# A change to a kernel

A Trainium2 kernel in raw Bass. Each change is traced through the code before it is run; then its result is given, and at the end why.

## The inputs

From the reference program:

~~~python
D_MODEL = 1024
BATCH = 1
SEQ = 512
DEPTH = 2
DEC_BATCH = 8
DEC_SEQ = 8
PAST_LEN = 512
PAGE_SIZE = 128
HEAD_DIM = 64
ML_HEADS = 4
RW_HEADS = 4
NSA_HEADS = 8
NSA_KV_HEADS = 2
NSA_GROUP = NSA_HEADS // NSA_KV_HEADS
ML_WIDTH = ML_HEADS * HEAD_DIM
RW_WIDTH = RW_HEADS * HEAD_DIM
NSA_WIDTH = NSA_HEADS * HEAD_DIM
KV_WIDTH = NSA_KV_HEADS * HEAD_DIM
MIX_WIDTH = ML_WIDTH + RW_WIDTH + NSA_WIDTH
ML_CHUNK = 64
ML_CONV = 4
ML_NORM_EPS = 1e-6
RW_LORA_W = 64
RW_LORA_A = 64
RW_LORA_G = 128
RW_GN_EPS = 64e-5
CMP_LEN = 32
CMP_STRIDE = 16
CMP_HID = 128
SEL_BLOCK = 64
SEL_TOPN = 8
WINDOW = 512
Q_BLOCK = 64
ROPE_THETA = 10000.0
D_FF = 2816
N_EXPERTS = 8
TOP_K = 2
D_EXP = 1408
RMS_EPS = 1e-6
NEG = -1e30
SEL_NEG = -1e9
FORCE_BONUS = 1e3
ML_COLS = 4 * ML_WIDTH + 2 * ML_HEADS
RW_COLS = 3 * RW_WIDTH + RW_LORA_W + RW_LORA_A + RW_LORA_G
NSA_COLS = NSA_WIDTH + 6 * KV_WIDTH + 3 * NSA_HEADS
N_IN = ML_COLS + RW_COLS + NSA_COLS
~~~

The reference program's inputs, by name, type and shape:

~~~text
x_prompt: float32 [1, 512, 1024]
x_sample: float32 [8, 8, 1024]
cache_nsa_kv: float32 [2, 40, 128, 4, 2, 64]
cache_win_kv: float32 [2, 8, 512, 2, 2, 64]
state_mlstm_C: float32 [2, 8, 4, 64, 64]
state_mlstm_n: float32 [2, 8, 4, 64]
state_mlstm_m: float32 [2, 8, 4]
state_mlstm_conv: float32 [2, 8, 3, 512]
state_rwkv_S: float32 [2, 8, 4, 64, 64]
state_rwkv_shift: float32 [2, 8, 1024]
page_table: int32 [8, 4]
norm_mix_w: float32 [2, 1024]
w_in: float32 [2, 1024, 3360]
ml_conv_w: float32 [2, 4, 512]
ml_conv_b: float32 [2, 512]
ml_b_i: float32 [2, 4]
ml_b_f: float32 [2, 4]
ml_norm_w: float32 [2, 256]
rw_mu: float32 [2, 1024]
rw_w0: float32 [2, 256]
rw_w2: float32 [2, 64, 256]
rw_a0: float32 [2, 256]
rw_a2: float32 [2, 64, 256]
rw_g2: float32 [2, 128, 256]
rw_k_k: float32 [2, 256]
rw_k_a: float32 [2, 256]
rw_r_k: float32 [2, 4, 64]
rw_ln_w: float32 [2, 256]
rw_ln_b: float32 [2, 256]
nsa_cmp_pos: float32 [2, 2, 32, 64]
nsa_cmp_w1: float32 [2, 2, 2048, 128]
nsa_cmp_w2: float32 [2, 2, 128, 64]
w_out: float32 [2, 1024, 1024]
norm_ffn_w: float32 [2, 1024]
ffn_w1: float32 [1, 1024, 2816]
ffn_w3: float32 [1, 1024, 2816]
ffn_w2: float32 [1, 2816, 1024]
moe_router: float32 [1, 1024, 8]
moe_w1: float32 [1, 8, 1024, 1408]
moe_w3: float32 [1, 8, 1024, 1408]
moe_w2: float32 [1, 8, 1408, 1024]
norm_final_w: float32 [1024]
~~~

## The kernel

This version passes the check below. Parts that the changes do not touch are left out, as marked.

~~~python
from contextlib import ExitStack
import numpy as np
import concourse.bass as bass
from concourse import mybir
F32 = mybir.dt.float32
F32R = mybir.dt.float32r
I32 = mybir.dt.int32
ALU = mybir.AluOpType
ACT = mybir.ActivationFunctionType
AX = mybir.AxisListType
P = 128
D = 1024
KD = D // P
SEQ = 512
NB = 8
TS = 8
NS_TOK = NB * TS
T = SEQ + NS_TOK
HALF = T // 2
PT = SEQ // P
TILES = [(i * P, P) for i in range(PT)] + [(SEQ, NS_TOK)]
# ... lines 22 to 24 left out
HD = 64
CMP = 31
STRIDE = 16
CLEN = 32
NBLK = 9
FC = 11
NEG = -1e30
SCALE = HD ** -0.5
CQ, CK, CV, CO = 0, 2, 4, 6
CR, CWA, CRK, CRV, CG = 8, 10, 11, 13, 15
CNQ, CCK, CCV, CSK, CSV, CWK, CWV, CGATE = 16, 20, 21, 22, 23, 24, 25, 26
# ... lines 36 to 38 left out
for _name, _w in (("nmix", 8), ("nffn", 8), ("convw", 16), ("convb", 4), ("mu", 8), ("w0", 2), ("a0", 2),
                  ("kk", 2), ("ka", 2), ("rk", 2), ("lnw", 2), ("lnb", 2), ("mlw", 2), ("gb", 1), ("flag", 1),
# ... lines 41 to 45 left out
def tables():
    c = {}
    i = np.arange(P)
    c["ident"] = np.eye(P)
    c["ones"] = np.ones((P, P))
    c["onesbd"] = (i[:, None] // HD == i[None, :] // HD) * 1.0
    rot = np.zeros((P, P))
    for o in (0, HD):
        for d in range(HD // 2):
            rot[o + d + HD // 2, o + d] = -1.0
            rot[o + d, o + d + HD // 2] = 1.0
    c["rot"] = rot
    pos = np.concatenate([np.arange(SEQ), np.tile(PAST + np.arange(TS), NB)]).astype(np.float32)
    half = HD // 2
# ... lines 60 to 65 left out
    c["tri"] = np.where(i[None, :] <= i[:, None], 0.0, NEG)
    c["mlp"] = np.where(up, 0.0, NEG)
    c["mls"] = np.where(up & seg, 0.0, NEG)
    st = i[:, None] < i[None, :]
    c["rwp"] = np.concatenate([st, up], 1) * 1.0
    c["rws"] = np.concatenate([(st & seg)[:, :64], (up & seg)[:, :64]], 1) * 1.0
# ... lines 72 to 74 left out
        m = ((i[:, None] // (2 * b) == i[None, :] // (2 * b)) & (i[:, None] // b % 2 == 0)
             & (i[None, :] // b % 2 == 1))
        lev.append(m.T if k else m)
    c["lev"] = np.concatenate(lev, 1) * 1.0
    c["bd"] = np.tile(c["onesbd"], (1, 2))
    b65 = np.repeat(np.arange(2), 65)
    c["bd65"] = np.tile((i[:, None] // HD == b65[None, :]) * 1.0, (1, 2))
    t64 = np.arange(64)
# ... lines 83 to 88 stand in the diff
    rb, rt = r // 32, r % TS
    col = np.arange(64)
    new = [((col[None, :] // TS == rb[:, None] + 4 * q) & (col[None, :] % TS <= rt[:, None])) for q in range(2)]
    c["newm"] = np.where(np.concatenate(new, 1), 0.0, NEG)
    c["winm"] = np.where(np.arange(8)[None, :] > rt[:, None], 0.0, NEG)
    c["same"] = ((rb[:, None] == rb[None, :]) & (rt[:, None] == rt[None, :])) * 1.0
    cs, ss = np.arange(CMP) * STRIDE, np.arange(NBLK) * HD
    ov = np.clip(np.minimum(cs[:, None] + CLEN, ss[None, :] + HD) - np.maximum(cs[:, None], ss[None, :]), 0, None)
# ... lines 97 to 100 left out
    for j in range(2):
        s = np.zeros((4, P))
        s[2 * j, :HD] = 1.0
        s[2 * j + 1, HD:] = 1.0
# ... lines 105 to 110 left out
def table_layout():
    at, col = {}, 0
    for k, v in tables().items():
        at[k] = (col, v.shape[0], v.shape[1])
        col += v.shape[1]
    return at, col
# ... lines 117 to 120 left out
class Chain:
    def __init__(self, eng, sem):
        self.eng, self.sem, self.n = eng, sem, 0
    def __call__(self, ins, *signals):
# ... lines 125 to 127 left out
        for s in signals:
            self.eng.sem_inc(s, 1)
class Space:
    def __init__(self, buf, start, end):
        self.buf, self.at, self.end = buf, start, end
    def take(self, *dims):
        n = int(np.prod(dims))
        assert self.at + n <= self.end, (self.at, n, self.end)
        v = self.buf[:, self.at:self.at + n]
        self.at += n
        if len(dims) == 2:
            v = v.rearrange("p (a b) -> p a b", b=dims[1])
        elif len(dims) == 3:
            v = v.rearrange("p (a b c) -> p a b c", b=dims[1], c=dims[2])
        elif len(dims) == 4:
            v = v.rearrange("p (a b c d) -> p a b c d", b=dims[1], c=dims[2], d=dims[3])
        return v
def build(nc, A):
    with ExitStack() as ctx:
        sems = {}
        FIRST = ("mix_norm", "proj_", "w_in_", "conv_", "shift_", "f_", "exp_args", "m_rows", "rows_", "m_out", "ml_",
# ... lines 149 to 151 left out
        def S(name):
            if name not in sems:
                part = name.startswith(FIRST)
                if part or name.startswith(SECOND):
                    if used[part] == len(shared):
                        shared.append(ctx.enter_context(nc.semaphore(f"part_{len(shared)}")))
                    sems[name] = shared[used[part]]
                    used[part] += 1
                else:
                    sems[name] = ctx.enter_context(nc.semaphore(name))
            return sems[name]
        def sb(name, cols):
            return ctx.enter_context(nc.sbuf_tensor(name, [P, cols], F32))
        ARENA = 21000
        place, at_ = {}, 2560 // 4
        for name, n_ in (("tab", TAB_W), ("x", KD * T), ("n", KD * T), ("cols", NCH * T), ("small", 1400),
                         ("h", 5 * 2 * 256), ("arena", ARENA), ("page", NB * PAGES)):
            place[name] = at_
            at_ += -(-n_ // 8) * 8
        def put_at(name, n_, at, dt=F32, rows=P):
            return nc.alloc_sbuf_tensor_at(name, [rows, n_], dt, offset=4 * at)
# ... lines 173 to 178 left out
        arena = put_at("arena", ARENA, place["arena"])
# ... lines 180 to 183 left out
        xl_buf = put_at("xl_buf", KD * T, place["arena"] + XL_AT, F32R)
        whl_buf = put_at("whl_buf", 6 * UNIT, place["arena"] + 3 * UNIT, F32R)
# ... lines 186 to 188 left out
        ps_buf = ctx.enter_context(nc.psum_tensor("ps_buf", [P, 8, 512], F32))
        def tb(name, rows=None, lo=0):
            c, r, w = TAB[name]
            return tab[lo:(rows or r), c:c + w]
        ident = tb("ident")
# ... lines 194 to 199 left out
        cols = cols_buf[:, :].rearrange("p (k t) -> p k t", t=T)
        HB = h_buf[:, :].rearrange("p (m i c) -> p m i c", m=2, i=5)
        sm = Space(small, 0, 1400)
        vec = sm.take(NV)
        state_in = sm.take(ST_W)
        state_out = sm.take(OUT_W)
        m0_in = sm.take(NB)
        nfin = sm.take(8)
        n64 = sm.take(40)
        n64b = sm.take(40)
        decb = sm.take(2, 12)
        posb = sm.take(4)
        omka = sm.take(2)
        router = sm.take(8, 8)
        prod = sm.take(2, 12)
        midp = sm.take(2, 4)
        gates = sm.take(5, 24)
        sgate = sm.take(2, 2, 3)
        stat = sm.take(4, 4)
        impz = sm.take(9)
        imps = sm.take(9)
        kbias = sm.take(8)
# ... lines 222 to 227 stand in the diff
        def bank(i, n=512, rows=P):
            return ps_buf[0:rows, i, 0:n]
        sync = nc.sync
        hsp = Space(h_buf, 0, 2560)
        rstd = hsp.take(T)
        ntmp = hsp.take(3, T)
        squares = cols_buf[:, 0:KD * T].rearrange("p (k t) -> p k t", t=T)
        split_v = split_buf[:, :].rearrange("p (k t) -> p k t", t=T)
        sp1 = Space(arena, 3 * UNIT + 2 * 2 * KD * P, XL_AT)
# ... lines 237 to 242 left out
        sp2 = Space(arena, 0, ARENA)
        R = sp2.take(12, T)
        G = sp2.take(T)
        GT = sp2.take(5, P)
# ... lines 247 to 257 left out
        sp3 = Space(arena, 0, ARENA)
# ... lines 259 to 282 left out
        kmask = cols_buf[:, 2048:2560].rearrange("p (b t) -> p b t", b=NB)
        umask = cols_buf[:, 0:1024].rearrange("p (b c) -> p b c", b=NB)
        vmask = cols_buf[:, 1024:2048].rearrange("p (b c) -> p b c", b=NB)
        hsq = tk_flat[:, 0:2560].rearrange("p (g d) -> p g d", d=HD)
        def kr(j, i, which, n, lo=0, hi=P):
            o = 2 * TILES[i][0] + which * n
            return KR[lo:hi, j, o:o + n]
        sp4 = Space(arena, 0, ARENA)
# ... lines 291 to 311 stand in the diff
        sg = sp6.take(2, T)
        combE = sp6.take(T)
        cTe = sp6.take(T)
        cT = sp6.take(T)
        lg = sp6.take(5, 8)
        lw = sp6.take(8, 40)
        htmp = Space(cols_buf, 2 * FC * T, NCH * T).take(2, T)
        def raw(slot, nk):
            return arena[:, slot * UNIT:slot * UNIT + nk * P]
# ... lines 321 to 323 left out
        def split_hi(a, slot, rslot, nk, size, *sig):
            a(nc.scalar.copy(part(slot, 0, nk, size), raw(rslot, nk)), *sig)
        def split_lo(g, slot, rslot, nk, size, *sig):
            g(nc.gpsimd.tensor_tensor(part(slot, 1, nk, size), raw(rslot, nk), part(slot, 0, nk, size).bitcast(F32),
                                      ALU.subtract), *sig)
        def two(b, rows=P):
            return ps_buf[0:rows, b:b + 2, 0:HALF]
        def halves(v):
            return v.rearrange("p (a t) -> p a t", a=2)
# ... lines 333 to 337 left out
        def unit_products(slot, nk, size, xh, xl, b, before=None):
            wh = part(slot, 0, nk, size).rearrange("p (k c) -> p k c", c=P)
            wl = part(slot, 1, nk, size).rearrange("p (k c) -> p k c", c=P)
            for k in range(nk):
                if before:
                    before(k)
                for n_, (w, m) in enumerate(((wh, xh), (wh, xl), (wl, xh))):
                    f_, l_ = k == 0 and n_ == 0, k == nk - 1 and n_ == 2
                    last = wide(b, w[:, k, :], m[:, k, :], f_, l_)
# ... lines 347 to 352 left out
        def norm_act(a, tag, rs, final=False):
# ... lines 354 to 358 left out
            if not final:
                for k in range(KD):
                    ac.wait_ge(S(tag + "_scaled"), k + 1)
                    a(ac.copy(XH[:, k, :], ntmp[:, k % 3, :]), S(tag + "_hi"))
        def norm_pe(tag):
            for k in range(KD):
                nc.tensor.wait_ge(S(tag + "_squares"), k + 1)
                last = wide(0, tb("ones"), squares[:, k, :], k == 0, k == KD - 1)
            last.then_inc(S(tag + "_sum"), 1)
        def norm_dve(v, tag, rs, w, final=False):
            ve = nc.vector
            ve.wait_ge(S(tag + "_sum"), 1)
            v(ve.tensor_scalar(halves(rs), two(0), 1.0 / D, 1e-6, ALU.mult, ALU.add), S(tag + "_mean"))
            ve.wait_ge(S(tag + "_root"), 1)
            v(ve.reciprocal(rs, rs))
            for k in range(KD + 1):
                if k < KD:
                    dst = hmix[:, k, :] if final else ntmp[:, k % 3, :]
                    v(ve.scalar_tensor_tensor(dst, x[:, k, :], w(k), rs, ALU.mult, ALU.mult),
                      S(tag + ("_done" if final else "_scaled")))
                if k and not final:
                    ve.wait_ge(S(tag + "_hi"), k)
                    v(ve.tensor_tensor(XL[:, k - 1, :], ntmp[:, (k - 1) % 3, :], XH[:, k - 1, :].bitcast(F32), ALU.subtract),
# ... lines 382 to 397 left out
        def proj_pe():
            for c in range(NCH):
                nc.tensor.wait_ge(S("proj_split"), c + 1)
                if c >= 3:
                    nc.tensor.wait_ge(S("proj_out"), c - 2)
# ... lines 403 to 406 left out
        def proj_act(a):
            for c in range(2):
                proj_hi(a, c)
            for c in range(NCH):
# ... lines 411 to 413 left out
                b = 2 + 2 * (c % 3)
                rest = SEQ - HALF
                s64 = ps_buf[:, b + 1, rest:HALF].rearrange("p (b t) -> p b t", t=TS)
                if c < 4 or 8 <= c < 16:
                    pad, k, h = (qkpad, c, 3) if c < 4 else (rwpad, c - 8, 1)
                    a(nc.scalar.copy(pad[:, k, h:h + HALF], bank(b, HALF)))
                    a(nc.scalar.copy(pad[:, k, h + HALF:h + SEQ], bank(b + 1, rest)))
# ... lines 421 to 426 stand in the diff
            for c in range(4):
                a(nc.scalar.activation(cols[:, c, :], cols[:, c, :], ACT.Silu))
                if c >= 2:
                    a(nc.scalar.mul(cols[:, c, :], cols[:, c, :], SCALE))
        def proj_dve(v):
            ve = nc.vector
            v(ve.memset(qkpad[:, :, 0:3], 0.0))
# ... lines 434 to 443 left out
            for c in range(4):
                ve.wait_ge(S("proj_out"), c + 1)
# ... lines 446 to 453 left out
            for c in range(8):
                ve.wait_ge(S("proj_out"), 8 + c + 1)
                for y, pad in both(8 + c):
                    n = SEQ if pad is pad_p else TS
                    now = pad(rwpad, c, 1, 1, n)
                    v(ve.tensor_tensor(y, pad(rwpad, c, 1, 0, n), now, ALU.subtract))
# ... lines 460 to 463 left out
        def onehot(h, n):
            return ident[0:4, h:h + 1].to_broadcast([4, n])
        def pairsel(j):
            return tb(f"pair{j}")
        RF, RL, RB, RM, RP, RU, RI, RD1, RD0, RT = range(10)
        def rows_dve(v):
# ... lines 470 to 484 left out
            v(ve.scalar_tensor_tensor(r(RL), r(RF), 0.0, r(RL), ALU.min, ALU.subtract))
            v(ve.tensor_tensor_scan(r(RB), tb("reset", 4), r(RL), 0.0, ALU.mult, ALU.add))
# ... lines 487 to 489 left out
            v(ve.tensor_tensor(r(RD0), r(RL), tb("kill", 4), ALU.add))
            v(ve.tensor_tensor_scan(r(RM), r(RD0), r(RD1), 0.0, ALU.add, ALU.max), S("m_rows"))
            v(ve.memset(r(RP, 0, P), 0.0))
            v(ve.tensor_copy(til(RP, P, SEQ), R[0:4, RM, P - 1:SEQ - P:P].unsqueeze(2).to_broadcast([4, PT - 1, P])))
            v(ve.tensor_copy(seg(RP), m0_in[0:4, :].unsqueeze(2).to_broadcast([4, NB, TS])))
            v(ve.tensor_tensor(r(RU), r(RB), r(RM), ALU.subtract))
            v(ve.tensor_tensor(r(RI), r(RU), r(RP), ALU.add))
            v(ve.tensor_tensor(G[0:4, :], ig, r(RB), ALU.subtract))
# ... lines 498 to 501 left out
            v(ve.tensor_tensor(til(RT), G[0:4, 0:SEQ].rearrange("p (c t) -> p c t", t=P),
                               seg12[0:4, 0, 0:4].unsqueeze(2).to_broadcast([4, 4, P]), ALU.add))
            v(ve.tensor_tensor(seg(RT), G[0:4, SEQ:T].rearrange("p (b t) -> p b t", t=TS),
                               seg12[0:4, 0, 4:12].unsqueeze(2).to_broadcast([4, NB, TS]), ALU.add), S("exp_args"))
# ... lines 506 to 520 left out
        def ml_pe():
# ... lines 522 to 535 left out
            for i, (t0, n) in enumerate(TILES):
                mask = tb("mlp" if n == P else "mls", n)[:, 0:n]
# ... lines 538 to 584 left out
        def ml_act(a):
            ac = nc.scalar
            for i, (t0, n) in enumerate(TILES):
                ac.wait_ge(S("ml_logd"), i + 1)
                ac.wait_ge(S("ml_kv_out"), 5)
                for h in range(4):
                    idx = (h % 2) * 2 + h // 2
                    a(ac.activation(DT[0:n, idx * n:idx * n + n], ps_buf[0:n, 0, h * n:h * n + n], ACT.Exp,
                                    bias=GT[0:n, i, h:h + 1]))
                ac.sem_inc(S("ml_D"), 1)
                if i < 4:
                    ac.wait_ge(S("ml_h"), i + 1)
        def ml_dve(v):
# ... lines 598 to 616 left out
            for i, (t0, n) in enumerate(TILES):
# ... lines 618 to 644 left out
                else:
# ... lines 646 to 654 left out
                    ve.sem_inc(S("ml_final"), 1)
# ... lines 656 to 687 left out
        def rwprep_act(a):
# ... lines 689 to 702 left out
            ac.sem_inc(S("rw_g_out"), 1)
# ... lines 704 to 708 left out
            ac.sem_inc(S("rw_kk_len"), 1)
# ... lines 710 to 715 left out
        def rwprep_dve(v):
            ve = nc.vector
            for j in range(2):
                v(ve.tensor_scalar(rkk[:, j, :], cols[:, CRK + j, :], V("kk", j), None, ALU.mult))
# ... lines 720 to 733 left out
            ve.sem_inc(S("rw_rk"), 1)
# ... lines 735 to 743 left out
            ve.sem_inc(S("rw_cum"), 1)
# ... lines 745 to 775 left out
        def rw_pe():
            pe = nc.tensor
            rounds = [0, 0]
            for group in RW_GROUPS:
                for s_, i in enumerate(group):
                    t0, n = TILES[i]
                    if s_:
                        pe.wait_ge(S("rw_tile" if group[0] else "rw_rows_out"), group[0] or len(TILES))
                    for b, m, sig in ((0, nbt, "rw_prods"), (2, kht, "rw_prods2")):
                        for h in range(4):
                            j, f = h // 2, h % 2
                            lo, hi = 64 * f, 64 * f + 64
# ... lines 788 to 816 left out
        def rw_tile_pe(i, s_):
            pe = nc.tensor
            t0, n = TILES[i]
# ... lines 820 to 876 left out
        def rw_dve(v):
# ... lines 878 to 880 left out
            for group in RW_GROUPS:
                n, L = TILES[group[0]][1], levels(group[0])
                mask = tb("rwp" if n == P else "rws", n)[:, 0:2 * n].unsqueeze(1).to_broadcast([n, 2, 2 * n])
# ... lines 884 to 923 left out
                ve.sem_inc(S("rw_inv"), 1)
# ... lines 925 to 928 left out
        def rw_tile_dve(v, i):
            ve = nc.vector
            t0, n = TILES[i]
# ... lines 932 to 954 left out
            if i == 4:
                for j in range(2):
# ... lines 957 to 961 left out
                    ve.sem_inc(S("rw_umask"), 1)
                ve.wait_ge(S("rw_add"), 2)
                for j in range(2):
# ... lines 965 to 967 left out
                    v(ve.tensor_tensor(S0s[:, j], S0s[:, j], prod[:, j, 4:12].unsqueeze(2).to_broadcast([P, NB, P]), ALU.mult))
                ve.sem_inc(S("rw_final"), 1)
        def hn_dve(v):
            ve = nc.vector
            hb = h_buf[:, :].rearrange("p (g d) -> p g d", d=HD)
            v(ve.tensor_reduce(n64, hb, AX.X, ALU.add))
            v(ve.tensor_scalar(n64, n64, 1.0 / HD, None, ALU.mult))
            v(ve.tensor_tensor(hb, hb, n64.unsqueeze(2).to_broadcast([P, 40, HD]), ALU.subtract))
            v(ve.tensor_tensor(hsq, hb, hb, ALU.mult))
            v(ve.tensor_reduce(n64b, hsq, AX.X, ALU.add))
            v(ve.tensor_scalar(n64b[:, 0:20], n64b[:, 0:20], 1.0 / HD, 1e-6, ALU.mult, ALU.add))
            v(ve.tensor_scalar(n64b[:, 20:40], n64b[:, 20:40], 1.0 / HD, 64e-5, ALU.mult, ALU.add), S("hn_var"))
            ve.wait_ge(S("hn_root"), 1)
            v(ve.reciprocal(n64b, n64b))
            v(ve.tensor_tensor(hb, hb, n64b.unsqueeze(2).to_broadcast([P, 40, HD]), ALU.mult), S("hn_done"))
            for m in range(2):
                for j in range(2):
                    ve.wait_ge(S("hn_T"), 2 * m + j + 1)
                    for a0, b0 in ((0, SEQ), (SEQ, T)):
                        b = bank(2 * (2 * m + j) + (a0 > 0), b0 - a0)
# ... lines 988 to 997 left out
        def hn_pe():
            pe = nc.tensor
            pe.wait_ge(S("hn_done"), 1)
            for m in range(2):
                for j in range(2):
                    for i, (t0, n) in enumerate(TILES):
                        b = 2 * (2 * m + j)
                        o = ps_buf[:, b, t0:t0 + n] if i < 4 else ps_buf[:, b + 1, 0:n]
                        last = pe.transpose(o, HB[0:n, m, i, P * j:P * j + P], ident[0:n, 0:n])
                    last.then_inc(S("hn_T"), 1)
        ROPED = [(CNQ, 0), (CNQ + 1, 1), (CNQ + 2, 2), (CNQ + 3, 3), (CSK, None), (CWK, None)]
        def cmp_pe():
            pe = nc.tensor
            for r_, (c, _) in enumerate(ROPED):
                if r_ >= 2:
                    pe.wait_ge(S("rope_out"), r_ - 1)
                b = 2 * (r_ % 2)
                wide(b, tb("rot"), cols[:, c, :]).then_inc(S("rope_rot"), 1)
            pe.wait_ge(S("rope_out"), 6)
            for w, c in enumerate((CSV, CWV)):
                for i, (t0, n) in enumerate(TILES):
                    o = ps_buf[0:n, 2 * w, i * P:i * P + P] if i < 4 else ps_buf[0:n, 2 * w + 1, 0:P]
                    last = pe.transpose(o, cols[:, c, t0:t0 + n], ident)
            last.then_inc(S("at_vrows"), 1)
            pe.wait_ge(S("at_gspread"), 4)
            for q in range(2):
                last = pe.matmul(ps_buf[:, 4, 24 * q:24 * q + 24], rtmp[64:88, P * q:P * q + P], ident[64:88, 64:88], start=True, stop=True)
# ... lines 1025 to 1027 left out
            for j in range(2):
# ... lines 1029 to 1032 left out
                for g in range(2):
                    lo = 64 * g
                    u = 2 * j + g
                    for p_ in range(CLEN):
                        pe.matmul(bank(2 * u, 9 * CMP), cw1[lo:lo + 64, p_, :],
                                  ckb[lo:lo + 64, :, j, p_:p_ + STRIDE * (CMP - 1) + 1:STRIDE],
                                  start=p_ == 0, stop=p_ == CLEN - 1)
                        last = pe.matmul(bank(2 * u + 1, 1), cw1[lo:lo + 64, p_, :],
                                         vec[lo:lo + 64, VEC["cpos"] + 32 * j + p_:VEC["cpos"] + 32 * j + p_ + 1],
                                         start=p_ == 0, stop=p_ == CLEN - 1)
                    last.then_inc(S("cmp_hid"), 1)
            pe.wait_ge(S("cmp_silu"), 4)
# ... lines 1045 to 1053 stand in the diff
            a(ac.activation(cols[64:88, CGATE, :], cols[64:88, CGATE, :], ACT.Sigmoid), S("at_gsig"))
            ac.wait_ge(S("cmp_bias"), 4)
            for u in range(4):
                a(ac.activation(hid[:, u, :], bank(2 * u, 9 * CMP), ACT.Silu, bias=posb[:, u:u + 1]), S("cmp_silu"))
        def cmp_dve(v):
            ve = nc.vector
            for r_, (c, q) in enumerate(ROPED):
                ve.wait_ge(S("rope_rot"), r_ + 1)
                b = 2 * (r_ % 2)
                dst = cols[:, c, :] if q is None else qrot[:, q, :]
# ... lines 1064 to 1069 stand in the diff
                                 cols[64:88, CGATE, SEQ:T].rearrange("p (b t) -> p b t", t=TS)), S("at_gspread"))
            for j in range(2):
                v(ve.tensor_copy(ckb[:, 8, j, :], cols[:, CCK + j, 0:SEQ]), S("cmp_in"))
            for w, src in ((0, None), (1, qrot)):
                for i in range(4):
                    s_ = cols[:, CNQ + i, SEQ:T] if src is None else qrot[:, i, SEQ:T]
                    dst = qrs[:, w, :].rearrange("p (b i t) -> p b i t", i=4, t=TS)[:, :, i, :]
                    v(ve.tensor_copy(dst, s_.rearrange("p (b t) -> p b t", t=TS)))
            ve.wait_ge(S("at_vrows"), 1)
            for w, dst in enumerate((svt, wvt)):
                v(ve.tensor_copy(dst[:, 0:4, :], bank(2 * w).rearrange("p (i c) -> p i c", i=4)))
                v(ve.tensor_copy(dst[0:64, 4, :], ps_buf[0:64, 2 * w + 1, 0:P]))
            ve.wait_ge(S("at_gates"), 1)
            for q in range(2):
                v(ve.tensor_tensor(sg24, ps_buf[:, 4, 24 * q:24 * q + 24], tb("rowi"), ALU.mult))
                v(ve.tensor_reduce(sgate[:, q, :, :], sg24.rearrange("p (g i k) -> p g k i", g=2, i=4), AX.X, ALU.add),
                  *([S("at_rows_out")] if q else []))
            for u in range(4):
                ve.wait_ge(S("cmp_hid"), u + 1)
# ... lines 1089 to 1209 stand in the diff
        SU = [(q, g) for q in range(2) for g in range(2)]
        def sa_pe():
            pe = nc.tensor
            for u, (q, g) in enumerate(SU):
                lo = 64 * g
                qc = slice(128 * q, 128 * q + 128)
                if g == 0:
                    for b in range(4):
# ... lines 1218 to 1221 left out
                for b in range(4):
                    last = pe.matmul(ps_buf[32 * b:32 * b + 32, 0, 0:CMP], qrs[lo:lo + 64, 0, 128 * q + 32 * b:128 * q + 32 * b + 32],
                                     ckT[lo:lo + 64, CMP * (4 * q + b):CMP * (4 * q + b) + CMP], start=True, stop=True)
                last.then_inc(S("sa_scores"), 1)
                pe.wait_ge(S("sa_p"), 3 * u + 1)
                pe.transpose(ps_buf[0:CMP, 2, 0:P], Sb[:, 0, 0:CMP], ident).then_inc(S("sa_T"), 1)
                pe.wait_ge(S("sa_PT"), 3 * u + 1)
                for b in range(4):
                    pe.matmul(ps_buf[32 * b:32 * b + 32, 4, 0:64], PTb[0:CMP, 0, 0, 32 * b:32 * b + 32],
                              cvt[0:CMP, 4 * q + b, g, :], start=True, stop=True)
                pe.matmul(bank(5, 9), PTb[0:CMP, 0, 0, :], tb("ov"), start=True, stop=True).then_inc(S("sa_pv"), 1)
                pe.wait_ge(S("sa_imp1"), u + 1)
                pe.matmul(bank(5, 9), tb("same"), impz, start=True, stop=True).then_inc(S("sa_imp"), 1)
                for br in (1, 2):
                    kq, kc = (skq, CSK) if br == 1 else (wkq, CWK)
                    vq, vt = (svq, svt) if br == 1 else (wvq, wvt)
                    pe.wait_ge(S("sa_acc"), 3 * u + br)
                    for b in range(4):
                        pe.matmul(ps_buf[32 * b:32 * b + 32, 0, 0:512], qrs[lo:lo + 64, 1, 128 * q + 32 * b:128 * q + 32 * b + 32],
                                  kq[lo:lo + 64, b, :], start=True, stop=True)
                    pe.matmul(bank(1, 64), qrs[lo:lo + 64, 1, qc], cols[lo:lo + 64, kc, SEQ:T], start=True,
                              stop=True).then_inc(S("sa_scores"), 1)
                    pe.wait_ge(S("sa_p"), 3 * u + br + 1)
                    for c in range(4):
                        pe.transpose(ps_buf[:, 2, P * c:P * c + P], Sb[:, 0, P * c:P * c + P], ident)
                    pe.transpose(ps_buf[0:64, 3, 0:P], Sb[:, 0, SEQ:T], ident).then_inc(S("sa_T"), 1)
                    pe.wait_ge(S("sa_PT"), 3 * u + br + 1)
                    for b in range(4):
                        o = ps_buf[32 * b:32 * b + 32, 4, 0:64]
                        r_ = slice(32 * b, 32 * b + 32)
                        for c in range(4):
                            pe.matmul(o, PTb[:, 0, c, r_], vq[:, b, c, lo:lo + 64], start=c == 0, stop=False)
                        last = pe.matmul(o, PTb[0:64, 0, 4, r_], vt[0:64, 4, lo:lo + 64], start=False, stop=True)
                    last.then_inc(S("sa_pv"), 1)
            pe.wait_ge(S("sa_unit"), 4)
            for q in range(2):
                last = pe.transpose(ps_buf[:, 6, P * q:P * q + P], osamp[:, q, :], ident)
            last.then_inc(S("sa_oT"), 1)
        def sa_act(a):
            ac = nc.scalar
            for u in range(4):
                for br in range(3):
# ... lines 1264 to 1270 stand in the diff
                        a(ac.copy(PTb[0:CMP, 0, 0, :], ps_buf[0:CMP, 2, 0:P]), S("sa_PT"))
                    else:
                        a(ac.copy(PTb[:, 0, 0:4, :], bank(2).rearrange("p (c t) -> p c t", t=P)))
                        a(ac.copy(PTb[0:64, 0, 4, :], ps_buf[0:64, 3, 0:P]), S("sa_PT"))
        def sa_dve(v):
            ve = nc.vector
            st = stat[:, 0, :]
            v(ve.memset(kbias, 0.0))
            for u, (q, g) in enumerate(SU):
                for br in range(3):
                    ve.wait_ge(S("sa_scores"), 3 * u + br + 1)
                    if br == 0:
                        src = bank(0, CMP)
                    else:
                        src = Sb[:, 0, :]
                        if br == 1:
                            v(ve.tensor_tensor(Sb[:, 0, 0:512].rearrange("p (s k) -> p s k", s=8),
                                               bank(0).rearrange("p (s k) -> p s k", s=8),
                                               kbias.unsqueeze(2).to_broadcast([P, 8, HD]), ALU.add))
                        else:
# ... lines 1291 to 1298 stand in the diff
                        v(ve.tensor_scalar(Sb[:, 0, 0:CMP], Sb[:, 0, 0:CMP], st[:, 3:4], None, ALU.mult), S("sa_p"))
                    else:
                        v(ve.tensor_tensor(st[:, 3:4], st[:, 3:4], sgate[:, q, g, br:br + 1], ALU.mult), S("sa_p"))
                    ve.wait_ge(S("sa_pv"), 3 * u + br + 1)
                    o = osamp[:, q, 64 * g:64 * g + 64]
                    if br == 0:
                        v(ve.tensor_scalar(o, bank(4, 64), sgate[:, q, g, 0:1], None, ALU.mult))
                        v(ve.tensor_copy(impz, bank(5, 9)), S("sa_imp1"))
                        ve.wait_ge(S("sa_imp"), u + 1)
                        v(ve.tensor_copy(imps, bank(5, 9)))
                        v(ve.tensor_reduce(iw[:, 6:7], imps[:, 1:7], AX.X, ALU.min))
                        v(ve.tensor_scalar(iw[:, 0:6], imps[:, 1:7], iw[:, 6:7], None, ALU.is_equal))
                        v(ve.tensor_tensor(iw[:, 0:6], iw[:, 0:6], tb("rank")[:, 0:6], ALU.mult))
                        v(ve.tensor_reduce(iw[:, 6:7], iw[:, 0:6], AX.X, ALU.max))
                        v(ve.tensor_scalar(kbias[:, 1:7], tb("rank")[:, 0:6], iw[:, 6:7], NEG, ALU.is_equal, ALU.mult))
                        ve.sem_inc(S("sa_acc"), 1)
                    else:
                        v(ve.scalar_tensor_tensor(o, bank(4, 64), st[:, 3:4], o, ALU.mult, ALU.add), S("sa_acc"),
                          *([S("sa_unit")] if br == 2 else []))
# ... lines 1318 to 1328 left out
        def wo_act(a):
            for k in range(KD):
                if k >= 2:
                    nc.scalar.wait_ge(S("wo_x"), k - 1)
                a(nc.scalar.copy(split_v[:, k % 2, :], hmix[:, k, :]), S("wo_x_hi"))
# ... lines 1334 to 1355 left out
        def wo_dve(v):
            ve = nc.vector
            for k in range(KD):
                ve.wait_ge(S("wo_x_hi"), k + 1)
                v(ve.tensor_tensor(XL[:, k, :], hmix[:, k, :], split_v[:, k % 2, :].bitcast(F32), ALU.subtract))
                v(ve.tensor_copy(XH[:, k, :], split_v[:, k % 2, :].bitcast(F32)), S("wo_x"))
            for c in range(KD):
                ve.wait_ge(S("wo_done"), c + 1)
                b = 2 * (c % 3)
                v(ve.tensor_tensor(halves(x[:, c, :]), halves(x[:, c, :]), two(b), ALU.add), S("wo_out"))
        def rt_pe():
            pe = nc.tensor
            pe.wait_ge(S("ffn_norm_done"), KD)
            for i, (t0, n) in enumerate(TILES):
                for k in range(KD):
                    for w, m in ((0, XH), (1, XL)):
                        last = pe.matmul(ps_buf[0:n, 2, 8 * i:8 * i + 8], m[:, k, t0:t0 + n].bitcast(F32),
# ... lines 1373 to 1375 left out
            for i, (t0, n) in enumerate(TILES):
                o = ps_buf[0:8, 3, t0:t0 + n] if i < 4 else ps_buf[0:8, 4, 0:n]
                last = pe.transpose(o, lw[0:n, 0, 8 * i:8 * i + 8], ident[0:n, 0:n])
# ... lines 1379 to 1420 left out
        def ex_sp(e):
            for u in range(NUN):
                sync.wait_ge(S("g_raw_free"), e * NUN + (u + 1))
                src = A["w13"][e * 2 * FC + u] if u < 2 * FC else A["w2"][e * KD + (u - 2 * FC)]
                sync.dma_start(raw(u % 3, nk_of(u)), src).then_inc(S(f"g_raw_in_{u % 3}"), 16)
# ... lines 1426 to 1440 left out
        def ex_pe(e):
            pe = nc.tensor
            for u in range(NUN):
                pe.wait_ge(S("g_w_ready"), e * NUN + (u + 1))
                if u < 2 * FC:
# ... lines 1446 to 1452 left out
                    if u == 1:
                        pe.wait_ge(S("g_gate_row"), e + 1)
                        wide(6, tb("ones")[0:8, :], cTe[0:8, :]).then_inc(S("g_gate"), 1)
# ... lines 1456 to 1482 left out
        def iteration_ends(eng, tag):
            eng.drain().then_inc(S(tag + "_arrived"), 1)
            eng.wait_ge(S(tag + "_go"), 1)
            eng.sem_inc(S(tag + "_left"), 1)
        def clear(tag):
# ... lines 1488 to 1501 left out
            sync.sem_inc(S(tag + "_go"), 1)
# ... lines 1503 to 1507 left out
        with nc.Block() as block:
            @block.vector
            def _(eng):
# ... lines 1511 to 1514 left out
                eng.sem_inc(S("g_out_free"), FREE_OUT)
                eng.sem_inc(S("g_h"), 2)
# ... lines 1517 to 1548 left out
            def _(eng):
# ... lines 1550 to 1579 left out
            def _(eng):
# ... lines 1581 to 1590 left out
            def _(eng):
                eng.wait_ge(S("g_in"), 80)
                eng.sem_inc(S("g_unit_done"), FREE_PARTS)
# ... lines 1594 to 1619 left out
            def _(eng):
# ... lines 1621 to 1625 left out
                eng.sem_inc(S("g_raw_free"), FREE_RAW)
                with eng.Fori(0, DEPTH) as l:
                    one = lambda name, k: A[name][bass.ds(k, 1)]
                    def ld(dst, name, k, sem):
                        eng.dma_start(dst, A[name][k]).then_inc(S(sem), 16)
# ... lines 1631 to 1668 left out
                    eng.dma_start(A["o_wkv"][l], cols[:, CWK:CWK + 2, :]).then_inc(S("kv_outs"), 16)
# ... lines 1670 to 1712 left out
def pack(inp):
# ... lines 1714 to 1716 left out
    at, w = table_layout()
# ... lines 1718 to 1726 left out
    cols = np.array(in_columns())
# ... lines 1728 to 1795 left out
def unpack(r):
# ... lines 1797 to 1817 left out
    st = r["o_state"]
# ... lines 1819 to 1827 left out
    return tuple(np.ascontiguousarray(a) for a in out)
def kernel(**inputs):
# ... lines 1830 to 1833 left out
    A = {}
    for name, a in arrays.items():
        A[name] = nc.dram_tensor("d_" + name, a.shape, mybir.dt.from_np(a.dtype), kind="ExternalInput").ap()
    for name, shape in OUTS.items():
        A[name] = nc.dram_tensor("d_" + name, shape, F32, kind="ExternalOutput").ap()
# ... lines 1839 to 1841 left out
~~~

## The check

Each version is built for the chip and then run in the instruction-level simulator with its race detector on. The run must end, and the outputs must be finite and agree with the reference within bounds. A version can fail by a data race, a semaphore race, a deadlock, NaN or inf, wrong values, a read of memory that it has not written, or a refusal by the build. The simulator fills memory that was never written with NaN and refuses most reads of bytes that still belong to an earlier tile. The race detector takes semaphore waits and drains, with what follows from them, as order. Queue order serves between TensorE's matmuls and transposes, except in the row-tile case below; on another engine it does not order a compute instruction's write after an earlier compute instruction's read, whatever the distance. It also counts as data races, when nothing orders them, two engines on one PSUM bank and 32-partition quadrant, reads included; two matmuls from different row tiles of one tiling mode into one bank and quadrant; and two Pool instructions in which different Q7 cores both read or both write the same 16 partitions, the cores being counted from each operand's start partition. A wait on an engine's compute instruction covers its earlier compute instructions. Most reads of SBUF or PSUM bytes last written under another tensor's name are refused, padding included.

## Change 1, to the kernel above

~~~diff
--- before.py
+++ after.py
@@ -83,6 +83,7 @@
     c["segbt"] = np.tile((np.arange(NB)[:, None] == t64[None, :] // TS).reshape(1, -1), (P, 1)) * 1.0
     c["segsb"] = (i[:, None] // TS == np.arange(NB)[None, :]) * 1.0
     cm = (np.arange(CMP) * STRIDE + CLEN - 1)[None, None, :] <= (np.arange(PT)[None, :, None] * P + i[:, None, None])
+    cm = np.concatenate([cm, np.zeros((P, PT, 1), bool)], 2)
     c["cm1"] = cm.reshape(P, -1) * 1.0
     c["cma"] = np.where(cm, 0.0, NEG).reshape(P, -1)
     r = i
@@ -222,6 +223,10 @@
         iw = sm.take(8)
         sg24 = sm.take(24)
         ups = sm.take(2, 4)
+        sums = sm.take(2, 3, 8)
+        cmax = sm.take(8)
+        wbr = sm.take(8)
+        assert sm.at <= 1400
         def V(name, k=0, lo=0, hi=P):
             c = VEC[name] + k
             return vec[lo:hi, c:c + 1]
@@ -291,21 +296,23 @@
         ckb = sp4.take(9, 2, 512)
         cw1 = sp4.take(CLEN, P)
         hid = sp4.take(4, 9 * CMP)
-        ckT = sp4.take(9 * CMP)
-        cvt = sp4.take(9, 2, HD)
+        ckT = sp4.take(9 * CMP + 1)
+        cvt = sp4.take(8, 2, HD)
+        cvbd = sp4.take(2, 4 * HD)
         cw2 = sp4.take(2, HD)
         qrs = sp4.take(2, NB * 32)
         svt = sp4.take(5, P)
         wvt = sp4.take(5, P)
         rtmp = sp4.take(T)
         osamp = sp4.take(2, P)
-        sp5 = Space(arena, 0, 9 * 1024 + 4096)
+        sp5 = Space(arena, 0, 9 * 1024 + 4096 + 4 * 9 * CMP)
         skq = sp5.take(4, 512)
         wkq = sp5.take(4, 512)
         svq = sp5.take(4, PAGES, P)
         wvq = sp5.take(4, 4, P)
-        Sb = sp5.take(2, T)
-        PTb = sp5.take(2, 5, P)
+        Sb = sp5.take(3, T)
+        PTb = sp5.take(3, 5, P)
+        obr = sp5.take(8, HD)
         oacc = sp5.take(4, 4, P)
         qrot = Space(cols_buf, 0, 4 * T).take(4, T)
         sp6 = Space(arena, 9 * UNIT, XL_AT)
@@ -421,6 +428,8 @@
                     a(nc.scalar.copy(pad_s(pad, k, h, h), s64), S("proj_out"))
                 elif c == CGATE:
                     a(nc.scalar.activation(halves(cols[:, c, :]), two(b), ACT.Identity, bias=V("gb")), S("proj_out"))
+                elif CNQ <= c < CNQ + 4:
+                    a(nc.scalar.mul(halves(cols[:, c, :]), two(b), SCALE), S("proj_out"))
                 else:
                     a(nc.scalar.copy(halves(cols[:, c, :]), two(b)), S("proj_out"))
             nc.scalar.wait_ge(S("conv_done"), 4)
@@ -1045,9 +1054,12 @@
             pe.wait_ge(S("cw2_in"), 16)
             for g in range(2):
                 pe.matmul(ps_buf[64 * g:64 * g + 64, g, 0:9 * CMP], cw2[:, 0, :], hid[:, g, :], start=True, stop=True)
-                for s_ in range(9):
-                    o = ps_buf[0:CMP, 2 + 2 * g, 64 * s_:64 * s_ + 64] if s_ < 8 else ps_buf[0:CMP, 3 + 2 * g, 0:64]
-                    last = pe.matmul(o, hid[:, 2 + g, CMP * s_:CMP * s_ + CMP], cw2[:, 1, :], start=True, stop=True)
+                for s_ in range(8):
+                    pe.matmul(ps_buf[0:CMP, 2 + g, 64 * s_:64 * s_ + 64], hid[:, 2 + g, CMP * s_:CMP * s_ + CMP],
+                              cw2[:, 1, :], start=True, stop=True)
+                for h in range(4):
+                    last = pe.matmul(ps_buf[32 * h:32 * h + CMP, 4 + g, 0:64], hid[:, 2 + g, CMP * 8:CMP * 9],
+                                     cw2[:, 1, :], start=True, stop=True)
             last.then_inc(S("cmp_kv"), 1)
         def cmp_act(a):
             ac = nc.scalar
@@ -1064,6 +1076,8 @@
                 v(ve.tensor_tensor(halves(rtmp), two(b), halves(tb("sin")), ALU.mult))
                 v(ve.tensor_tensor(dst, cols[:, c, :], tb("cos"), ALU.mult))
                 v(ve.tensor_tensor(dst, dst, rtmp, ALU.add), S("rope_out"))
+            v(ve.memset(cvbd, 0.0))
+            v(ve.memset(ckT[:, 9 * CMP:], 0.0))
             ve.wait_ge(S("at_gsig"), 1)
             for i in range(4):
                 v(ve.tensor_copy(rtmp[64:88, 0:256].rearrange("p (b i t) -> p b i t", i=4, t=TS)[:, :, i, :],
@@ -1089,121 +1103,142 @@
                 v(ve.tensor_copy(posb[:, u:u + 1], bank(2 * u + 1, 1)), S("cmp_bias"))
             ve.wait_ge(S("cmp_kv"), 1)
             for g in range(2):
-                v(ve.tensor_copy(ckT[64 * g:64 * g + 64, :], ps_buf[64 * g:64 * g + 64, g, 0:9 * CMP]))
-                v(ve.tensor_copy(cvt[0:CMP, 0:8, g, :], ps_buf[0:CMP, 2 + 2 * g, :].rearrange("p (s d) -> p s d", s=8)))
-                v(ve.tensor_copy(cvt[0:CMP, 8, g, :], ps_buf[0:CMP, 3 + 2 * g, 0:64]))
-        UNITS = [(i, h, g, br) for i in range(PT) for h in range(4) for g in range(2) for br in range(3)]
+                v(ve.tensor_copy(ckT[64 * g:64 * g + 64, 0:9 * CMP], ps_buf[64 * g:64 * g + 64, g, 0:9 * CMP]))
+                v(ve.tensor_copy(cvt[0:CMP, :, g, :], ps_buf[0:CMP, 2 + g, :].rearrange("p (s d) -> p s d", s=8)))
+                for h in range(4):
+                    r_ = slice(32 * h, 32 * h + CMP)
+                    v(ve.tensor_copy(cvbd[r_, g, 64 * h:64 * h + 64], ps_buf[r_, 4 + g, 0:64]))
+        UNITS = [(i, br, g, h) for i in range(PT) for br in range(3) for g in range(2) for h in range(4)
+                 if br or (g, h) == (0, 0)]
         NU = len(UNITS)
+        TILE_NU = NU // PT
         def width(u):
-            i, h, g, br = UNITS[u]
-            return CMP if br == 0 else P * (i + 1)
+            i, br, g, h = UNITS[u]
+            return P * (i + 1) if br else 8 * 32
+        def ends_branch(u):
+            return 0 <= u < NU and (u == NU - 1 or UNITS[u + 1][1] != UNITS[u][1])
         def at_pe():
             pe = nc.tensor
             def scores(u):
-                i, h, g, br = UNITS[u]
-                lo, t0, n = 64 * g, P * i, width(u)
-                if u >= 2:
-                    pe.wait_ge(S("at_exp"), u - 1)
-                q = (cols[lo:lo + 64, CNQ + h, t0:t0 + P] if br == 0 else qrot[lo:lo + 64, h, t0:t0 + P])
+                i, br, g, h = UNITS[u]
+                t0, n, b = P * i, width(u), u % 3
+                if u >= 3:
+                    pe.wait_ge(S("at_exp"), u - 2)
                 if br == 0:
-                    kk = ckT[lo:lo + 64, 8 * CMP:9 * CMP]
-                    mask = tb("cma")[:, CMP * i:CMP * i + CMP]
+                    for m in range(8):
+                        lo, h = 64 * (m // 4), m % 4
+                        last = pe.matmul(ps_buf[:, b, 32 * m:32 * m + 32], cols[lo:lo + 64, CNQ + h, t0:t0 + P],
+                                         ckT[lo:lo + 64, 8 * CMP:9 * CMP + 1], start=True, stop=True)
                 else:
-                    kk = cols[lo:lo + 64, CSK if br == 1 else CWK, 0:n]
-                    mask = tb("tri")
-                pe.matmul(bank(u % 2, n), q, kk, start=True, stop=False)
-                m = mask.shape[1]
-                pe.matmul(ps_buf[:, u % 2, n - m:n], ident, mask, start=False, stop=True).then_inc(S("at_scores"), 1)
+                    lo = 64 * g
+                    pe.matmul(bank(b, n), qrot[lo:lo + 64, h, t0:t0 + P], cols[lo:lo + 64, CSK if br == 1 else CWK, 0:n],
+                              start=True, stop=False)
+                    last = pe.matmul(ps_buf[:, b, n - P:n], ident, tb("tri"), start=False, stop=True)
+                last.then_inc(S("at_scores"), 1)
             def turn(u):
-                i, h, g, br = UNITS[u]
-                n = width(u)
-                pe.wait_ge(S("at_ready"), u + 1)
+                i, br, g, h = UNITS[u]
+                if br == 0:
+                    pe.wait_ge(S("at_seen"), i + 1)
+                else:
+                    pe.wait_ge(S("at_exp"), u + 1)
                 if u >= 2:
                     pe.wait_ge(S("at_PT"), u - 1)
-                for c in range((n + P - 1) // P):
-                    w = min(P, n - P * c)
-                    last = pe.transpose(ps_buf[0:w, 2 + u % 2, P * c:P * c + P], Sb[:, u % 2, P * c:P * c + w], ident)
+                for c in range(width(u) // P):
+                    last = pe.transpose(ps_buf[:, 3 + u % 2, P * c:P * c + P], Sb[:, u % 3, P * c:P * c + P], ident)
                 last.then_inc(S("at_T"), 1)
             def weigh(u):
-                i, h, g, br = UNITS[u]
-                n = width(u)
+                i, br, g, h = UNITS[u]
                 pe.wait_ge(S("at_PT"), u + 1)
-                if u >= 2:
-                    pe.wait_ge(S("at_acc"), u - 1)
-                cs = (n + P - 1) // P
-                for c in range(cs):
-                    w = min(P, n - P * c)
-                    val = cvt[0:CMP, 8, g, :] if br == 0 else (svt if br == 1 else wvt)[:, c, 64 * g:64 * g + 64]
-                    last = pe.matmul(bank(4 + u % 2, 64), PTb[0:w, u % 2, c, :], val, start=c == 0, stop=c == cs - 1)
+                if i and (br == 0 or (g, h) == (0, 0)):
+                    pe.wait_ge(S("at_acc"), 3 * (i - 1) + br + 1)
+                if br == 0:
+                    for g in range(2):
+                        last = pe.matmul(ps_buf[:, 5, 256 * g:256 * g + 256], PTb[:, u % 3, g, :], cvbd[:, g, :],
+                                         start=True, stop=True)
+                else:
+                    o = ps_buf[:, 5 + br, 64 * (4 * g + h):64 * (4 * g + h) + 64]
+                    for c in range(i + 1):
+                        last = pe.matmul(o, PTb[:, u % 3, c, :], (svt if br == 1 else wvt)[:, c, 64 * g:64 * g + 64],
+                                         start=c == 0, stop=c == i)
                 last.then_inc(S("at_pv"), 1)
-            for s_ in range(NU + 2):
+            for s_ in range(NU + 3):
                 if s_ < NU:
                     scores(s_)
-                if 1 <= s_ <= NU:
-                    turn(s_ - 1)
-                if s_ >= 2:
-                    weigh(s_ - 2)
+                if 2 <= s_ < NU + 2:
+                    turn(s_ - 2)
+                if s_ >= 3:
+                    weigh(s_ - 3)
+            pe.wait_ge(S("at_acc"), 3 * PT)
             for h in range(4):
-                if h == 0:
-                    pe.wait_ge(S("at_acc"), NU)
                 for i in range(PT):
                     last = pe.transpose(ps_buf[:, h, P * i:P * i + P], oacc[:, i, h, :], ident)
                 last.then_inc(S("at_oT"), 1)
         def at_act(a):
             ac = nc.scalar
-            for s_ in range(NU + 1):
-                if s_ < NU:
-                    u = s_
-                    ac.wait_ge(S("at_max"), u + 1)
-                    if u >= 2:
-                        ac.wait_ge(S("at_T"), u - 1)
-                    a(ac.activation(Sb[:, u % 2, 0:width(u)], bank(u % 2, width(u)), ACT.Exp, scale=SCALE,
-                                    bias=stat[:, u % 4, 1:2], accum_out=stat[:, u % 4, 2:3]), S("at_exp"))
-                if s_ >= 1:
-                    u = s_ - 1
-                    n = width(u)
-                    ac.wait_ge(S("at_T"), u + 1)
-                    if u >= 2:
-                        ac.wait_ge(S("at_pv"), u - 1)
-                    if n == CMP:
-                        a(ac.copy(PTb[0:CMP, u % 2, 0, :], ps_buf[0:CMP, 2 + u % 2, 0:P]), S("at_PT"))
-                    else:
-                        a(ac.copy(PTb[:, u % 2, 0:n // P, :], bank(2 + u % 2, n).rearrange("p (c t) -> p c t", t=P)),
-                          S("at_PT"))
-        def at_dve(v):
-            ve = nc.vector
             for s_ in range(NU + 2):
                 if s_ < NU:
                     u = s_
-                    st = stat[:, u % 4, :]
-                    ve.wait_ge(S("at_scores"), u + 1)
-                    v(ve.tensor_reduce(st[:, 0:1], bank(u % 2, width(u)), AX.X, ALU.max))
-                    v(ve.tensor_scalar(st[:, 1:2], st[:, 0:1], -SCALE, None, ALU.mult), S("at_max"))
-                if 1 <= s_ <= NU:
-                    u = s_ - 1
-                    i, h, g, br = UNITS[u]
-                    st = stat[:, u % 4, :]
-                    ve.wait_ge(S("at_exp"), u + 1)
+                    i, br, g, h = UNITS[u]
+                    ac.wait_ge(S("at_max"), u + 1)
                     if br == 0:
-                        w = Sb[:, u % 2, 0:CMP]
-                        v(ve.tensor_tensor(w, w, tb("cm1")[:, CMP * i:CMP * i + CMP], ALU.mult), S("at_ready"))
-                        v(ve.tensor_reduce(st[:, 2:3], w, AX.X, ALU.add))
-                        v(ve.tensor_scalar(st[:, 2:3], st[:, 2:3], 1e-30, None, ALU.max))
+                        w = Sb[:, u % 3, 0:width(u)]
+                        a(ac.activation(w, w, ACT.Exp), S("at_exp"))
                     else:
-                        ve.sem_inc(S("at_ready"), 1)
+                        if u >= 3:
+                            ac.wait_ge(S("at_T"), u - 2)
+                        m = 4 * g + h
+                        a(ac.activation(Sb[:, u % 3, 0:width(u)], bank(u % 3, width(u)), ACT.Exp,
+                                        bias=stat[:, u % 4, 1:2], accum_out=sums[:, i % 2, br, m:m + 1]), S("at_exp"))
                 if s_ >= 2:
                     u = s_ - 2
-                    i, h, g, br = UNITS[u]
-                    st = stat[:, u % 4, :]
-                    k = 3 * (4 * g + h) + br
-                    v(ve.reciprocal(st[:, 3:4], st[:, 2:3]))
-                    v(ve.tensor_tensor(st[:, 3:4], st[:, 3:4], gates[:, i, k:k + 1], ALU.mult))
+                    n = width(u)
+                    ac.wait_ge(S("at_T"), u + 1)
+                    if u >= 3:
+                        ac.wait_ge(S("at_pv"), u - 2)
+                    a(ac.copy(PTb[:, u % 3, 0:n // P, :], bank(3 + u % 2, n).rearrange("p (c t) -> p c t", t=P)),
+                      S("at_PT"))
+        def at_dve(v):
+            ve = nc.vector
+            for s_ in range(NU + 5):
+                if s_ < NU:
+                    u = s_
+                    i, br, g, h = UNITS[u]
+                    ve.wait_ge(S("at_scores"), u + 1)
+                    if br:
+                        v(ve.tensor_reduce(stat[:, u % 4, 1:2], bank(u % 3, width(u)), AX.X, ALU.max, negate=True), S("at_max"))
+                    else:
+                        w = Sb[:, u % 3, 0:256].rearrange("p (m k) -> p m k", m=8)
+                        if u >= 3:
+                            ve.wait_ge(S("at_T"), u - 2)
+                        v(ve.tensor_tensor(w, bank(u % 3, 256).rearrange("p (m k) -> p m k", m=8),
+                                           tb("cma")[:, 32 * i:32 * i + 32].unsqueeze(1).to_broadcast([P, 8, 32]), ALU.add))
+                        v(ve.tensor_reduce(cmax, w, AX.X, ALU.max))
+                        v(ve.tensor_tensor(w, w, cmax.unsqueeze(2).to_broadcast([P, 8, 32]), ALU.subtract), S("at_max"))
+                if 1 <= s_ <= NU and UNITS[s_ - 1][1] == 0:
+                    u = s_ - 1
+                    i = UNITS[u][0]
+                    w = Sb[:, u % 3, 0:256].rearrange("p (m k) -> p m k", m=8)
+                    ve.wait_ge(S("at_exp"), u + 1)
+                    v(ve.tensor_tensor(w, w, tb("cm1")[:, 32 * i:32 * i + 32].unsqueeze(1).to_broadcast([P, 8, 32]), ALU.mult),
+                      S("at_seen"))
+                    v(ve.tensor_reduce(sums[:, i % 2, 0, :], w, AX.X, ALU.add))
+                    v(ve.tensor_scalar(sums[:, i % 2, 0, :], sums[:, i % 2, 0, :], 1e-30, None, ALU.max))
+                if ends_branch(s_ - 4):
+                    u = s_ - 4
+                    i, br, g, h = UNITS[u]
+                    v(ve.reciprocal(wbr, sums[:, i % 2, br, :]))
+                    v(ve.tensor_tensor(wbr, wbr, gates[:, i, br::3], ALU.mult))
                     ve.wait_ge(S("at_pv"), u + 1)
-                    o = oacc[:, i, h, 64 * g:64 * g + 64]
-                    if br == 0:
-                        v(ve.tensor_scalar(o, bank(4 + u % 2, 64), st[:, 3:4], None, ALU.mult), S("at_acc"))
-                    else:
-                        v(ve.scalar_tensor_tensor(o, bank(4 + u % 2, 64), st[:, 3:4], o, ALU.mult, ALU.add), S("at_acc"))
+                    for g in range(2):
+                        dst = oacc[:, i, :, 64 * g:64 * g + 64]
+                        src = ps_buf[:, 5 + br, 256 * g:256 * g + 256].rearrange("p (h d) -> p h d", h=4)
+                        f_ = wbr[:, 4 * g:4 * g + 4].unsqueeze(2).to_broadcast([P, 4, HD])
+                        if br == 0:
+                            v(ve.tensor_tensor(dst, src, f_, ALU.mult))
+                        else:
+                            v(ve.tensor_tensor(obr[:, 4 * g:4 * g + 4, :], src, f_, ALU.mult))
+                            v(ve.tensor_tensor(dst, dst, obr[:, 4 * g:4 * g + 4, :], ALU.add))
+                    ve.sem_inc(S("at_acc"), 1)
             for h in range(4):
                 ve.wait_ge(S("at_oT"), h + 1)
                 v(ve.tensor_copy(hmix[:, 4 + h, 0:SEQ], bank(h)))
@@ -1264,7 +1299,7 @@
                     n = CMP if br == 0 else T
                     ac.wait_ge(S("sa_max"), 3 * u + br + 1)
                     src = bank(0, CMP) if br == 0 else Sb[:, 0, :]
-                    a(ac.activation(Sb[:, 0, 0:n], src, ACT.Exp, scale=SCALE, bias=stat[:, 0, 1:2],
+                    a(ac.activation(Sb[:, 0, 0:n], src, ACT.Exp, bias=stat[:, 0, 1:2],
                                     accum_out=stat[:, 0, 2:3]), S("sa_exp"))
                     ac.wait_ge(S("sa_T"), 3 * u + br + 1)
                     if br == 0:
@@ -1291,8 +1326,7 @@
                             v(ve.tensor_copy(Sb[:, 0, 0:512], bank(0)))
                             v(ve.tensor_tensor(Sb[:, 0, 0:8], Sb[:, 0, 0:8], tb("winm"), ALU.add))
                         v(ve.tensor_tensor(Sb[:, 0, SEQ:T], bank(1, 64), tb("newm")[:, 64 * q:64 * q + 64], ALU.add))
-                    v(ve.tensor_reduce(st[:, 0:1], src, AX.X, ALU.max))
-                    v(ve.tensor_scalar(st[:, 1:2], st[:, 0:1], -SCALE, None, ALU.mult), S("sa_max"))
+                    v(ve.tensor_reduce(st[:, 1:2], src, AX.X, ALU.max, negate=True), S("sa_max"))
                     ve.wait_ge(S("sa_exp"), 3 * u + br + 1)
                     v(ve.reciprocal(st[:, 3:4], st[:, 2:3]))
                     if br == 0:
~~~

### Trace

1. The diff, in order.
   - Tables: `cm` gains a zero column, so `cm1` and `cma` hold 4 × 32 = 128 columns.
   - Small space: `sums`, `cmax` and `wbr` are added, with an assert at 1400.
   - sp4: `ckT` takes 280, `cvt` 8 blocks, `cvbd` 2 × 256. sp5: a later end, third slots of `Sb` and `PTb`, and `obr`.
   - Projection: columns CNQ to CNQ+3 are multiplied by SCALE.
   - Compression: values go to banks 2 and 3, and block 8 to banks 4 and 5 at partitions 32h.
   - cmp_dve: two memsets, and copies into `cvbd`.
   - Attention: new unit list, score banks 0 to 2, transpose banks 3 and 4, output banks 5 to 7, semaphore `at_seen`, and `ready` gone.
   - sa: `scale=SCALE` removed, maximum negated in the reduce.

2. Tables. `np.concatenate([cm, np.zeros((P, PT, 1), bool)], 2)` joins (128,4,31) with (128,4,1). Readers slice `32 * i` to `32 * i + 32`; at i = 3 that is 96:128, the exact end. The pad column holds 0 in `cm1` and NEG in `cma`, and both printed readers use stride 32.

3. Spaces. sp4 starts ckb 9216, cw1 4096, hid 1116, reaching 14428. The new sp5 end is 9216 + 4096 + 1116 = 14428. `Sb` takes 1728, `PTb` 1920, `obr` 512 and `oacc` 2048, 6208 in all. `skq` and `wkq` take 2048 each, as does `wvq`. With PAGES at 4, `svq` takes another 2048, and the sum is 14400. PAGES is set in a left-out line; an overflow would need a larger value. `oacc` now lies over `hid`. Could a write there meet PE still reading `hid`? The last `hid` matmul carries `cmp_kv`, and DVE waits for it before at_dve.

4. SCALE. The rotation is linear and applied after the multiply, so `qrot` carries the factor, as do the `qrs` copies from `cols` and `qrot`. Both exponentials drop their scale. In sa the masks are now unscaled, but NEG still drives the exponent to zero. The negated maximum in `st[:, 1:2]` equals the old bias for scaled scores.

5. Compressed values. For h = 3 the output is partitions 96 to 126 of bank 4 + g, M = 31, whose start is a legal column tile. K is 128 for all of them, so no row tiles differ. `cvbd` is memset before its copies, so rows 31, 63, 95 and 127 read as zeros. `ckT[:, 9 * CMP:]` is column 279, which the score operand 248:280 includes, and its memset writes it. What used these arena bytes in the preceding stage is in left-out lines.

6. Unit list. Each tile has 1 + 8 + 8 = 17 units, so NU = 68. Unit 0 is (0,0,0,0), units 1 to 8 are branch 1, 9 to 16 branch 2. `ends_branch` is true at 0, 8, 16, 17, and finally 67.

7. Branch 0 scores, unit 0: b = 0. `for m in range(8)` sets `lo, h = 64 * (m // 4), m % 4`. For m = 0 to 3 the operands are partitions 0 to 63; for m = 4 to 7 they are partitions 64 to 127. All write `ps_buf[:, b, 32 * m:32 * m + 32]`, 128 partitions of one bank. Does anything stand between m = 3 and m = 4? The loop body holds no wait; the only one, `at_exp`, precedes the loop and is skipped for u < 3. The row tile follows the operands' start partition, so K = 64 places these in row tiles 0 and 64 of one tiling mode. The Trainium skill's PSUM page states that different row tiles may not access one bank at the same time, that hardware does not prevent it, and that such writes raise a collision or give wrong sums. Disjoint columns do not help, since the conflict is per bank and quadrant. Queue order between TensorE instructions does not serve across row tiles of one tiling mode in one bank and quadrant under the check. The conflict recurs at u = 17 in bank 17 % 3 = 2, at u = 34 in bank 1, and at u = 51 in bank 0.

8. Does the old form show the same pattern? Old consecutive scores alternated banks `u % 2`, and reuse of a bank waited on `at_exp`. The new branch 1 units likewise reuse bank u % 3 only after `at_exp` at u - 2, so they are separated; only the eight-matmul loop is exposed.

9. Branch sums. ACT writes `sums[:, i % 2, br, m:m + 1]` through `accum_out`. DVE at s_ = u + 4 runs `v(ve.reciprocal(wbr, sums[:, i % 2, br, :]))` ahead of `ve.wait_ge(S("at_pv"), u + 1)`. Is the read ordered? For u = 8, s_ = 12 waits `at_scores` 13; PE's scores(12) waited `at_exp` 10, so exponentials 0 to 9 are finished. For the last, u = 67, s_ = 71 and the `if s_ < NU` block does not run. The latest scores wait was `at_scores` 68 at s_ = 67, which carries `at_exp` 65 only, covering units 0 to 64. The other late wait, `at_pv` 60 for u = 59, is older. Units 65, 66 and 67 write columns 5 to 7 with nothing ordering the read after them. This is a second race, and DVE arrives there directly after signalling `at_max` 68.

10. Slots. `Sb` slot u % 3 in branch 0 is written by DVE after `at_T` at u - 2, freeing unit u - 3. ACT rewrites it in place after `at_max`, and DVE multiplies after `at_exp`; turn(u) waits `at_seen` i + 1. `PTb` slot reuse waits `at_pv` u - 2, so unit u - 3 was weighed. These close.

11. Output banks. Branch 0's two `start=True` matmuls at bank 5 columns 0 and 256 accumulate nothing afterwards. In banks 6 and 7 the (g, h) groups run one after another, each closed before the next starts, on disjoint columns. The reuse wait is `at_acc` at 3(i - 1) + br + 1; for i = 1, br = 0 that is 1, given at DVE's s_ = 4, before PE's weigh(17). No cycle appears.

12. Weighing. The values appear right when order holds, and no missing write or illegal operand shows. Step 7 is met first: from the first tile, on every schedule, two row tiles write one bank and quadrant with no wait. Step 9 adds an unordered read of `sums` at the last branch. Both are unordered accesses, so the forecast is a data race report.

Verdict before the run: it fails with a data race (chance of passing: 4 in 100).

### Result

The version failed with a data race.

~~~text
PsumBankConflict: PSUM bank conflict (core 0): PE WRITE(ps_buf) and the earlier PE WRITE(ps_buf) both use PSUM bank 0, partitions 0-31, and nothing orders them: the earlier instruction is PE instruction #2345 and engine PE is only synchronized with PE instructions through #2341. PSUM collision: two Tensor Engine matmuls from different row tiles (stationary operands at SBUF partitions 0 and 64, tiling mode 64x128) write the same PSUM bank quadrant (partitions 0-127 and 0-127) without ordering. The PE array runs different row tiles of one tiling mode concurrently; on trn2 this is NRT error 1004 (PSUM_COLLISION) at 4 or more fp32 columns per matmul and silently wrong sums at 1-2 columns.
Prior Instruction I-7488 :  PE Matmult out=[dt.float32@ps_buf_set+96:[[4096, 128], [1, 32]]] in=[dt.float32@arena_55_set+14676:[[21000, 64], [1, 32]], dt.float32@cols_buf_52_set+10944:[[15552, 64], [1, 128]]] start_tensor_calc=True stop_tensor_calc=True tile_size=(64, 128) tile_position=(0, 0) 
Current Instruction I-7489 :  PE Matmult out=[dt.float32@ps_buf_set+128:[[4096, 128], [1, 32]]] in=[dt.float32@arena_55_set+1358676:[[21000, 64], [1, 32]], dt.float32@cols_buf_52_set+1004544:[[15552, 64], [1, 128]]] start_tensor_calc=True stop_tensor_calc=True tile_size=(64, 128) tile_position=(64, 0) 
~~~

## Trying a fix

Step 7 found it: #2345 and the current instruction are m = 3 and m = 4 of unit 0, columns 96 and 128 of bank 0, row tiles 0 and 64, unordered. They need a completion wait between them. Step 9's early read of `sums` lacks order too and is mended.

~~~diff
--- before.py
+++ after.py
@@ -1128,4 +1128,7 @@
                     for m in range(8):
                         lo, h = 64 * (m // 4), m % 4
+                        if m == 4:
+                            last.then_inc(S("at_half"), 1)
+                            pe.wait_ge(S("at_half"), i + 1)
                         last = pe.matmul(ps_buf[:, b, 32 * m:32 * m + 32], cols[lo:lo + 64, CNQ + h, t0:t0 + P],
                                          ckT[lo:lo + 64, 8 * CMP:9 * CMP + 1], start=True, stop=True)
@@ -1227,7 +1230,7 @@
                     u = s_ - 4
                     i, br, g, h = UNITS[u]
+                    ve.wait_ge(S("at_pv"), u + 1)
                     v(ve.reciprocal(wbr, sums[:, i % 2, br, :]))
                     v(ve.tensor_tensor(wbr, wbr, gates[:, i, br::3], ALU.mult))
-                    ve.wait_ge(S("at_pv"), u + 1)
                     for g in range(2):
                         dst = oacc[:, i, :, 64 * g:64 * g + 64]
~~~

The matmul at m = 3 signals completion, and PE waits for count i + 1 before m = 4, so row tile 0 is finished. `at_pv` at u + 1 follows the transpose copy and thus every exponential of the branch, so `sums` is ordered. Neither wait closes a cycle. The new semaphore is likely cleared each layer as `at_seen` is. What remains is a hidden fault in left-out lines or in the values. Chance of passing: 85 in 100.

The patched version passed the check.

The run confirms that the patched version passes; it was not run on a chip. The patch cures the fault. In each branch 0 unit PE now holds the matmuls from m = 4 on until the one at m = 3 has completed, so the two row tiles no longer overlap there. The moved `at_pv` wait makes `reciprocal` and the gate multiply wait for the weighing as well, where `at_exp` at u + 1 would have done. No run tested that hunk alone. That `at_half` is cleared each layer was a guess at left-out lines, as "likely" says.

## Why change 1 failed

The deciding rule is in the message and in the Trainium skill's PSUM page: different row tiles of one tiling mode may not write one bank and quadrant together without ordering. The page measured error 1004 at four or more columns, and these matmuls have 32, so on a chip the pair can raise that error.

Before the change each (i, h, g, br) unit had `bank(u % 2, n)` to itself, with one `lo = 64 * g` for its score matmul, and the bank came back only after the `at_exp` wait.

The trace in hindsight. The forecast was right. Step 7 decided it, and it holds. Step 9's second race was not reported, since the run stopped earlier, and the patched version orders that read, so no run shows the race itself. Its count is off by one unit. Before scores(67), PE has run weigh(63), which waits for `at_PT` 64, and ACT gives that signal after the exponential of unit 65. So `at_scores` 68 carries units 0 to 65, and column 5 is ordered. Only units 66 and 67, columns 6 and 7, are left unordered, so the race that the step names is still there by the printed waits. Step 3's PAGES and step 5's earlier use of the arena rested on left-out lines; the patched version leaves both layouts as they were and passes, so neither hurt under the check.

To carry over. When matmuls of several heads are packed into one PSUM bank, check the start partition of each one's operands: with K = 64, two matmuls of one tiling mode whose operands start at partitions 0 and 64, in either order, need order between them beyond the queue if they write the same bank and quadrant. When a read of a sum stands ahead of the wait that would cover its writer, recount at the last trip what the earlier waits carry, and include the signals that reach the reader through another engine.
